# A change to a kernel

A Trainium2 kernel in Tile. Each change is traced through the code before it is run; then its result is given, and at the end why.

## The inputs

From the reference program:

~~~python
D_MODEL = 1024
BATCH = 1
SEQ = 512
DEPTH = 1
HEAD_DIM = 64
ROPE_DIM = HEAD_DIM // 4
ROPE_THETA = 500000.0
NORM_EPS = 1e-6
ATTN_SCALE = HEAD_DIM ** -0.5
NSA_HEADS = 8
NSA_GROUPS = 2
NSA_REP = NSA_HEADS // NSA_GROUPS
CMP_LEN = 32
CMP_STRIDE = 16
CMP_HIDDEN = 256
SEL_BLOCK = 64
SEL_TOPN = 8
WINDOW = 512
WIN_QBLOCK = 128
NSA_QCHUNK = 64
MOBA_HEADS = 8
MOBA_BLOCK = 256
MOBA_TOPK = 3
MOBA_QCHUNK = 16
PAD_MULT = 256
D_FF = ((-(-8 * D_MODEL // 3)) + 255) // 256 * 256
PLE_DIM = 256
IN_SPLITS = ((NSA_HEADS * HEAD_DIM,) + (NSA_GROUPS * HEAD_DIM,) * 6 + (3 * NSA_HEADS,)
             + (MOBA_HEADS * HEAD_DIM,) * 3 + (D_MODEL, D_MODEL))
IN_COLS = sum(IN_SPLITS)
IN_CUTS = tuple(int(c) for c in np.cumsum(IN_SPLITS)[:-1])
kernel_name = 'hybrid_nsa_moba_swiglu_ple'
_drawn_inputs = setup_inputs
def setup_inputs(seed: int = 0) -> dict:
    key = jax.random.key(seed)
    ks = jax.random.split(key, 25)
    def normal(k, shape, scale):
        return jax.random.normal(k, shape, jnp.float32) * scale
    def gain(k, n):
        return 1.0 + 0.1 * jax.random.normal(k, (DEPTH, n), jnp.float32)
    L, dh = DEPTH, HEAD_DIM
    nsa_w, moba_w = NSA_HEADS * dh, MOBA_HEADS * dh
    return {
        'x': normal(ks[0], (BATCH, SEQ, D_MODEL), 1.0),
        'p': normal(ks[1], (DEPTH, BATCH, SEQ, PLE_DIM), 1.0),
        'positions': jnp.tile(jnp.arange(SEQ, dtype=jnp.int32)[None, :], (BATCH, 1)),
        'g_mix': gain(ks[2], D_MODEL),
        'w_in': normal(ks[3], (L, D_MODEL, IN_COLS), D_MODEL ** -0.5),
        'nsa_q_gain': gain(ks[4], dh),
        'nsa_kc_gain': gain(ks[5], dh),
        'nsa_ks_gain': gain(ks[6], dh),
        'nsa_kw_gain': gain(ks[7], dh),
        'nsa_pe_k': normal(ks[8], (L, CMP_LEN, dh), 0.1),
        'nsa_pe_v': normal(ks[9], (L, CMP_LEN, dh), 0.1),
        'nsa_ck_w1': normal(ks[10], (L, CMP_LEN * dh, CMP_HIDDEN), (CMP_LEN * dh) ** -0.5),
        'nsa_ck_w2': normal(ks[11], (L, CMP_HIDDEN, dh), CMP_HIDDEN ** -0.5),
        'nsa_cv_w1': normal(ks[12], (L, CMP_LEN * dh, CMP_HIDDEN), (CMP_LEN * dh) ** -0.5),
        'nsa_cv_w2': normal(ks[13], (L, CMP_HIDDEN, dh), CMP_HIDDEN ** -0.5),
        'moba_q_gain': gain(ks[14], dh),
        'moba_k_gain': gain(ks[15], dh),
        'w_up_nsa': normal(ks[16], (L, nsa_w, D_MODEL), nsa_w ** -0.5),
        'w_up_moba': normal(ks[17], (L, moba_w, D_MODEL), moba_w ** -0.5),
        'w_out': normal(ks[18], (L, D_MODEL, D_MODEL), D_MODEL ** -0.5),
        'g_ffn': gain(ks[19], D_MODEL),
        'w_ffn_in': normal(ks[20], (L, D_MODEL, 2 * D_FF), D_MODEL ** -0.5),
        'w_ffn_out': normal(ks[21], (L, D_FF, D_MODEL), D_FF ** -0.5),
        'g_ple': gain(ks[22], D_MODEL),
        'w_ple_gate': normal(ks[23], (L, D_MODEL, D_MODEL), D_MODEL ** -0.5),
        'w_ple_proj': normal(ks[24], (L, PLE_DIM, D_MODEL), PLE_DIM ** -0.5),
    }
def setup_inputs(seed=0):
    import zlib
    import numpy as np
    out = dict(_drawn_inputs(seed))
    spreads = {}
    factors = {'nsa_q_gain': 7.878,
     'nsa_kc_gain': 8.0,
     'nsa_ks_gain': 8.0,
     'nsa_kw_gain': 8.0,
     'nsa_pe_k': 8.0,
     'nsa_pe_v': 4.021,
     'moba_q_gain': 7.311,
     'moba_k_gain': 7.804,
     'g_ple': 3.466}
    for name, (base, spread) in spreads.items():
        noise = np.random.default_rng([zlib.crc32(name.encode()), seed]).standard_normal(out[name].shape)
        drawn = base * np.exp(spread * noise) if base else spread * noise
        out[name] = __import__('jax').numpy.asarray(drawn.astype(out[name].dtype))
    for name, factor in factors.items():
        out[name] = (out[name] * factor).astype(out[name].dtype)
    return out
~~~

## The kernel

This version passes the check below. Parts that the changes do not touch are left out, as marked.

~~~python
from contextlib import ExitStack, nullcontext
import numpy as np
import concourse.bass as bass
import concourse.tile as tile
from concourse import mybir
from concourse._compat import with_exitstack
from concourse.masks import make_identity
F32 = mybir.dt.float32
F32R = mybir.dt.float32r
I32 = mybir.dt.int32
AF = mybir.ActivationFunctionType
OP = mybir.AluOpType
AX = mybir.AxisListType
PSUM = bass.MemoryType.PSUM
S = 512
D = 1024
KT = D // 128
QT = S // 128
DH = 64
DFF = 2816
NF = DFF // 128
HF = NF // 2
FQ = HF * 512
NP = NF // 2
IQ = NP * 1024
I_SUMS = [(i * 2048, min(IQ, (i + 1) * 2048)) for i in range(6)]
I_NAMES = ("g11", "g12", "s1", "s2", "s3", "s4", "g22")
I_SRC = dict(s2=("s1", "g11"), s4=("s2", "g12"))
PG_ORDER = ("p11", "p12", "ps1", "ps2", "ps3", "ps4", "p22")
W_ORDER = ("w11", "ws1", "ws4", "ws2", "ws3", "w12", "w22")
IN_ORDER = [(nm, p) for nms, ps_ in ((("g11", "g12"), (0, 1)), (("s1",), (0, 1)), (("s2", "s3", "s4", "g22"), (0, 1))) for p in ps_ for nm in nms]
IN_ORDER += [(nm, p) for p in range(2, NP) for nm in ("g11", "s1", "s2", "g12", "s3", "s4", "g22")]
F_ORDER = ("f11", "f12", "fs2", "fs1", "fs3", "fs4", "f22")
EPS = 1e-6
NCMP = 32
CH = 256
BIG = 1.0e30
WARM = 10
BIG_BUFS = 33
FILL_RATE = (0.95, 0.65, 80)
BEFORE_UM = 3
SCALE = "vvva"
INV_FREQ = [float.fromhex(v) for v in (
    "0x1.0000000000000p+0", "0x1.8d275e0000000p-3", "0x1.3411900000000p-5", "0x1.ddee9c0000000p-8",
    "0x1.72ba440000000p-10", "0x1.1f91f00000000p-12", "0x1.be21880000000p-15", "0x1.5a0f4e0000000p-17")]
def split_two_pi():
    from fractions import Fraction
    rest = Fraction(6283185307179586476925286766559, 10 ** 30)
    parts = []
    for _ in range(6):
        e = 0
        while rest * 2 ** e < 32:
            e += 1
        q = int(rest * 2 ** e)
        parts.append(float(Fraction(q, 2 ** e)))
        rest -= Fraction(q, 2 ** e)
    return parts
class Weights:
    def __init__(self, nc, tc, pool, units):
        self.nc, self.tc, self.pool, self.units = nc, tc, pool, units
        self.last = None
        self.raw, self.done, self.kept = {}, {}, {}
        self.n_raw = self.n_split = self.n_get = 0
        self.depth = 2
    def load(self, upto):
        while self.n_raw < min(upto, len(self.units)):
            i = self.n_raw
            self.n_raw += 1
            key, src, n, how = self.unit(i)
            if src is None:
                continue
            make = self.other if how.get("apart") else self.raw_tile
            t = make(f"wr{i}")
            for a, b in self.pieces(i, n):
                with self.tc.issue_after(self.last) if self.last else nullcontext():
                    self.last = self.nc.sync.dma_start(t[:, a:b], src[:, a:b]).ins
            self.raw[i] = t
    def unit(self, i):
        u = self.units[i]
        return u if len(u) == 4 else (*u, {})
    def raw_tile(self, name):
        return self.pool.tile([128, 1024], F32, name=name, tag="wr", bufs=3)
    def half_tiles(self, i):
        return [self.pool.tile([128, 1024], F32R, name=f"w{x}{i}", tag=f"w{x}", bufs=4) for x in "hl"]
    def pieces(self, i, n):
        return [(0, n // 2), (n // 2, n)] if i == 0 else [(0, n)]
    def parts(self):
        i = self.n_split
        self.load(i + 1)
        self.n_split += 1
        key, src, n, how = self.unit(i)
        if src is None:
            t, more = (self.kept.pop(k) for k in how["sum"])
            self.nc.vector.tensor_tensor(t[:, :n], t[:, :n], more[:, :n], op=OP.add)
        else:
            t = self.raw.pop(i)
        if how.get("keep"):
            self.kept[key] = t
        h, l = how["tiles"](i) if "tiles" in how else self.half_tiles(i)
        self.done[i] = (h, l)
        for a, b in self.pieces(i, n):
# ... lines 102 to 104 left out
    def split(self, upto):
        while self.n_split < min(upto, len(self.units)):
            run(self.parts())
    def ahead(self):
        self.split(self.n_get + 2)
    def get(self, key):
        i = self.n_get
        assert self.units[i][0] == key, (self.units[i][0], key)
        self.n_get += 1
        self.split(i + self.depth)
        self.load(i + 6)
        return self.done.pop(i)
def run(gen):
    for _ in gen:
        pass
def weave(main, side, ratio=1.0, later=None, turn=0):
    acc, alive = 0.0, True
    for n, _ in enumerate(main):
        acc += ratio if later is None or n < turn else later
        while acc >= 1.0 and alive:
            acc -= 1.0
            try:
# ... lines 127 to 132 left out
def delay(gen, n):
    for _ in range(n):
        yield
    yield from gen
def chain(*gens):
    for g in gens:
        yield from g
def ordered(pattern, **gens):
    for c in pattern:
        if c != ".":
            next(gens[c], None)
        yield
    for g in gens.values():
        run(g)
def steps(gen, n):
    for _ in range(n):
        next(gen, None)
class Slabs:
    def __init__(self, make, name, dt=F32R):
        self.make, self.name, self.dt, self.tiles = make, name, dt, {}
    def tile(self, i):
        if i not in self.tiles:
            self.tiles[i] = self.make(f"{self.name}{i}", self.dt)
        return self.tiles[i]
    def __getitem__(self, k):
        return self.tile(k // 2)[:, k % 2, :]
@with_exitstack
def hybrid_kernel(ctx: ExitStack, tc: tile.TileContext, a, out):
    nc = tc.nc
    cp = ctx.enter_context(tc.tile_pool(name="cp", bufs=1))
    big = ctx.enter_context(tc.tile_pool(name="big", bufs=BIG_BUFS))
    wp = ctx.enter_context(tc.tile_pool(name="wp", bufs=3))
    pp = ctx.enter_context(tc.tile_pool(name="pp", bufs=3))
    sp = ctx.enter_context(tc.tile_pool(name="sp", bufs=5))
    ps = ctx.enter_context(tc.tile_pool(name="ps", bufs=1, space=PSUM))
    dp = ctx.enter_context(tc.tile_pool(name="dp", bufs=1, space=bass.MemoryType.DRAM))
    V, A, G, T = nc.vector, nc.scalar, nc.gpsimd, nc.tensor
    fs = {nm: dp.tile([128, FQ], F32, name=nm) for nm in ("fs1", "fs2", "fs3", "fs4")}
    gs = {nm: dp.tile([128, IQ], F32, name=nm) for nm in ("gs1", "gs3")}
    gs.update({nm: dp.tile([128, 2112], F32, name=nm)[:, :2048] for nm in ("gs2", "gs4")})
    wsd = {nm: dp.tile([128, 2112], F32, name=nm)[:, :2048] for nm in ("ws1", "ws2", "ws3", "ws4")}
    pgd = {nm: dp.tile([128, 2112], F32, name=nm)[:, :2048] for nm in ("ps1", "ps2", "ps3", "ps4")}
    ppd = [dp.tile([128, 512], F32, name=f"ppd{i}") for i in range(QT)]
    def t4(name, dt=F32R):
        return big.tile([128, 2, 512], dt, name=name, tag="t4")
    def flat(t):
        return t.rearrange("p a b -> p (a b)")
    def slabs(name, dt=F32R):
        return Slabs(t4, name, dt)
    def t2(name, dt=F32):
        return sp.tile([128, 512], dt, name=name, tag="t2", bufs=6)
    def t5(name, dt=F32):
        return pp.tile([128, 1280], dt, name=name, tag="t5")
    def bank(name, tag, dt=F32):
        return ps.tile([128, 512], dt, name=name, tag=tag, bufs=2)
    def four(name, tags):
        return [bank(f"{name}{t}", tags[t // 2]) for t in range(QT)]
    def small(name, shape, dt=F32, bufs=2):
        return sp.tile(shape, dt, name=name, tag=name.rstrip("0123456789_"), bufs=bufs)
    def mixed(*names):
        for i in range(4):
            for nm in names:
                yield (nm, i), a[nm][i], {"cb": 512, "cc": 560}.get(nm, 1024), dict(apart=nm in ("k1","cb","v1","cc"))
    in_big = dict(tiles=lambda i: [flat(t4(f"w{x}{i}")) for x in "hl"])
    units = [*mixed("qm")]
    units += [(("kvc", i), a["kvc"][i], 1024) for i in range(2)]
    units += [*mixed("km", "k1"), *mixed("cb"), *mixed("v1", "qn"), *mixed("cc"), *mixed("vm")]
    units += [(("ga", i), a["ga"][i], 1024) for i in (*range(8, 16), *range(BEFORE_UM))]
    units += [(("um", i), a["um"][i], 1024) for i in range(4)]
    units += [(("ga", i), a["ga"][i], 1024) for i in range(BEFORE_UM, 8)]
    units += [(("un", i), a["un"][i], 1024) for i in range(4)]
    for nm in W_ORDER:
        src = wsd[nm] if nm in wsd else a[nm]
        units += [((nm, i), src[:, i * 1024:i * 1024 + 1024], 1024, dict(in_big if nm in ("w11", "ws1") else {}, apart=i == 1)) for i in range(2)]
    units.append((("pj", 0), a["pj"][0], 1024))
    for nm, p in IN_ORDER:
        if nm in I_SRC and p > 1:
            units.append(((nm, p), None, 1024, dict(sum=[(k, p) for k in I_SRC[nm]], keep=nm == "s2")))
        else:
            src = a[nm] if nm[0] == "g" else gs["g" + nm]
            how = dict(keep=nm in ("g11", "s1", "g12"), apart=nm in ("s1", "g12")) if p > 1 else dict(apart=p == 1)
            units.append(((nm, p), src[:, p * 1024:(p + 1) * 1024], 1024, how))
    for nm in F_ORDER:
        src = fs[nm] if nm in fs else a[nm]
        for i in range(6):
            n = 1024 if i < 5 else FQ - 5120
            units.append(((nm, i), src[:, i * 1024:i * 1024 + n], n, dict(apart=i % 2 == 1)))
    for nm in PG_ORDER:
        src = pgd[nm] if nm in pgd else a[nm]
        if nm == "ps1":
            units.append((("pj", 1), a["pj"][1], 1024))
        units += [((nm, i), src[:, i * 1024:i * 1024 + 1024], 1024, dict(in_big if nm in ("p11", "p12") else {}, apart=i == 1)) for i in range(2)]
    W = Weights(nc, tc, wp, units)
    W.other = lambda name: t5(name)[:, :1024]
    warm = cp.tile([128, 1], F32, name="warm")
    V.memset(warm, 0.0)
    A.activation(warm, warm, AF.Sin)
    gv = cp.tile([128, 3, KT], F32, name="gv")
    A.dma_start(gv, a["gv"])
    pos_i = cp.tile([128, 5], I32, name="pos_i")
# ... lines 233 to 235 left out
    def norm_split(src, gain, h, l):
        return (A.activation(h, src, AF.Copy, scale=gain).ins,
                V.scalar_tensor_tensor(l, src, gain, h.bitcast(F32), op0=OP.mult, op1=OP.subtract).ins)
    ssum = cp.tile([128, 512], F32, name="ssum")
    def add_square(src, first):
        if first:
            A.activation(ssum, src, AF.Square)
        else:
            q = t2("sqx")
            A.activation(q, src, AF.Square)
            G.tensor_tensor(ssum, ssum, q, op=OP.add)
    ones = cp.tile([128, 128], F32, name="ones")
    V.memset(ones, 1.0)
    wb = bank("warm", "v")
    for _ in range(WARM):
        T.matmul(wb[:, 0:128], ones, ones, start=True, stop=True)
# ... lines 252 to 263 left out
    sq = cp.tile([128, QT], F32, name="sq")
# ... lines 265 to 267 left out
    hg = cp.tile([128, 6, 16], F32, name="hg")
    nc.sync.dma_start(hg, a["hg"].rearrange("(o h) d -> o h d", o=1).broadcast_to([128, 6, 16]))
    kg = cp.tile([128, 6], F32, name="kg")
    nc.sync.dma_start(kg[0:64], a["hgT"])
    pe = cp.tile([128, 2, 16], F32, name="pe")
    nc.sync.dma_start(pe, a["pe"])
    ident = cp.tile([128, 128], F32, name="ident")
    make_identity(nc, ident)
    identr = cp.tile([128, 128], F32R, name="identr")
    V.tensor_copy(identr, ident)
    pos_sum = cp.tile([64, 64], F32, name="pos_sum")
    V.tensor_copy(pos_sum, ident[0:64, 0:64])
    G.affine_select(pos_sum, pos_sum, pattern=[[0, 64]], base=-31, channel_multiplier=1,
                    compare_op=OP.not_equal, fill=1.0)
    half_neg = cp.tile([128, 32], F32, name="half_neg")
    V.memset(half_neg, -0.5)
    big_mask = cp.tile([128, 512], F32, name="big_mask")
    G.memset(big_mask, 0.0)
    G.affine_select(big_mask[:, 384:512], big_mask[:, 384:512], pattern=[[-1, 128]], base=0,
                    channel_multiplier=1, compare_op=OP.is_ge, fill=BIG)
    cmp_one = cp.tile([128, 1, NCMP], F32, name="cmp_one")
    cmp_big = cp.tile([128, QT, NCMP], F32, name="cmp_big")
    G.memset(cmp_one, 1.0)
    G.memset(cmp_big, 0.0)
    for t, f in ((cmp_one, 0.0), (cmp_big, BIG)):
        G.affine_select(t, t, pattern=[[128, t.shape[1]], [-16, NCMP]], base=-31, channel_multiplier=1,
                        compare_op=OP.is_ge, fill=f)
    cs2 = cp.tile([128, 5, 16], F32, name="cs2")
    sn2 = cp.tile([128, 5, 16], F32, name="sn2")
    def rope_tables():
# ... lines 298 to 311 left out
        pi = 3.1415925
        V.tensor_scalar(ang, ang, pi, -pi, op0=OP.min, op1=OP.max)
        ab = small("rb_", [128, 5, 8], bufs=1)
        V.scalar_tensor_tensor(ab, ang, -1.0, ang, op0=OP.mult, op1=OP.max)
# ... lines 316 to 320 left out
    def rms_stats(name, tags="ss", sums=None):
# ... lines 322 to 327 left out
        rn = cp.tile([128, QT], F32, name=name + "rn")
        G.tensor_tensor(rn, ms, half_neg[:, :QT], op=OP.pow)
        rhn = cp.tile([128, QT], F32, name=name + "rh")
# ... lines 331 to 336 left out
        rb = cp.tile([128, 512], F32, name="rb", tag="rb", bufs=1)
        V.tensor_copy(rb, c)
        return rb, rn, rhn
    def natural(nm, n, banks):
        for u in range(4):
            wh, wl = W.get((nm, u))
# ... lines 343 to 354 left out
    def tmm(o, wh, wl, j, h, l, start, stop):
        sl = slice(j * 128, (j + 1) * 128)
        with tc.issue_after(anchors[-1]) if anchors else nullcontext():
            T.matmul(o, wh[:, sl], h, start=start, stop=False)
            T.matmul(o, wh[:, sl], l, start=False, stop=False)
            T.matmul(o, wl[:, sl], h, start=False, stop=stop)
    def ttile(key, o):
        wh, wl = W.get(key)
        for kt in range(KT):
            tmm(o, wh, wl, kt, xh[kt], xl[kt], kt == 0, kt == KT - 1)
            yield
# ... lines 366 to 391 left out
        def rope(g, t0):
            m = g.shape[1]
            e4 = g[p].rearrange("p k (h d) -> p k h d", d=DH)
            w = t2("rope")[p]
            ra = w[:, 0:m * nh * 16].rearrange("p (k h d) -> p k h d", k=m, d=16)
            rc = w[:, 256:256 + m * nh * 16].rearrange("p (k h d) -> p k h d", k=m, d=16)
            tb = lambda t: t.unsqueeze(2).to_broadcast([np_, m, nh, t.shape[2]])
            G.tensor_tensor(ra, e4[:, :, :, 0:16], tb(ct[p, t0:t0 + m]), op=OP.mult)
            G.tensor_tensor(rc[:, :, :, 0:8], e4[:, :, :, 8:16], tb(st[p, t0:t0 + m, 0:8]), op=OP.mult)
            G.tensor_tensor(rc[:, :, :, 8:16], e4[:, :, :, 0:8], tb(st[p, t0:t0 + m, 8:16]), op=OP.mult)
            marks.append(G.tensor_tensor(e4[:, :, :, 0:16], ra, rc, op=OP.add).ins)
# ... lines 403 to 409 left out
    def split_turned(src, hl, gain):
        g = None if gain is None else gain[src[1]]
        x, hi, lo = src[0], hl[src[1]], hl[slice(64, 128) if src[1].start == 0 else slice(0, 64)]
        if g is None:
            A.activation(hi, x, AF.Copy)
            V.tensor_sub(lo, x, hi.bitcast(F32))
        else:
            A.activation(hi, x, AF.Copy, scale=g)
            V.scalar_tensor_tensor(lo, x, g, hi.bitcast(F32), op0=OP.mult, op1=OP.subtract)
    def turned(parts, tag, dst, gain):
        b = bank("tb", tag)
        for t, x in enumerate(parts):
            T.transpose(b[:, tts(t)], x, ident)
        for i in range(2):
            half = slice(64 * i, 64 * i + 64)
            split_turned((b[half], half), dst[:, i], gain)
    swaps = {}
    def swap(src, name, queue):
        if name not in swaps:
            t = swaps[name] = t4("k2" + name)
            queue.dma_start(t[0:64].bitcast(F32), src[64:128].bitcast(F32))
            queue.dma_start(t[64:128].bitcast(F32), src[0:64].bitcast(F32))
    def put_v(src, rn, dst):
        v = src.rearrange("p (h d) -> p h d", d=DH)
        A.activation(dst[:, :, 0:DH], v, AF.Copy, scale=rn)
        V.scalar_tensor_tensor(dst[:, :, DH:128], v, rn, dst[:, :, 0:DH].bitcast(F32), op0=OP.mult, op1=OP.subtract)
    def norm_heads(nm, banks, tables):
        W.ahead()
        es = [t4(f"{nm}e{i}", F32) for i in range(2)]
        return es, head_norm(banks, 8, 128, es, rn0, 0, tables)
    def finish(rest):
        for f in rest:
            f()
            yield
    def heads(es, dst, tags, gain):
        for n in range(4):
            turned([es[t // 2][:, t % 2, n * 128:(n + 1) * 128] for t in range(QT)], tags[n % len(tags)], dst.tile(n), gain)
            yield
# ... lines 448 to 459 left out
    r20 = cp.tile([128, QT], F32, name="r20")
# ... lines 461 to 464 left out
    def gain_tables(i, t0=0, n=QT):
        c, s = (cp.tile([128, n, 16], F32, name=f"g{x}{i}") for x in "cs")
        for o, t, j in ((c, cs2, 0), (s[:, :, 0:8], sn2[:, :, 0:8], 8), (s[:, :, 8:16], sn2[:, :, 8:16], 0)):
            w = o.shape[2]
            G.tensor_tensor(o, t[:, t0:t0 + n], hg[:, i, j:j + w].unsqueeze(1).to_broadcast([128, n, w]), op=OP.mult)
        tables[i] = c, s
    gain_tables(4)
    run(nat)
    QM, KM, QN = slabs("QM"), slabs("KM"), slabs("QN")
# ... lines 474 to 477 left out
    XX = {}
    pes = cp.tile([128, 2, 2, 16], F32R, name="pes")
# ... lines 480 to 509 left out
    GT = slabs("GT", F32)
    def gates(i0, i1, tag="a"):
        for i in range(i0, i1):
            o = bank("ga", tag)
            yield from ttile(("ga", i), o)
            z = GT[i]
            V.tensor_tensor(z, o, rb0, op=OP.mult)
            A.activation(z, z, AF.Tanh)
    KN = [t4(f"KN{i}") for i in range(2)]
    VNt = [t4(f"VN{i}") for i in range(2)]
    VN = [flat(t).rearrange("p (k g d) -> p k g d", k=QT, g=2) for t in VNt]
    ginv = cp.tile([128, QT, 24], F32, name="ginv")
    def kv_chunk(banks, i, gi, tag):
        W.ahead()
        for tt in range(QT):
# ... lines 525 to 535 left out
        def rest():
            split = head_norm([raw[:, tt] for tt in range(QT)], 2, 128, [e], rn0, 0, tables[gi])[0]
            yield
            split()
            yield
            turned([e[:, tt] for tt in range(QT)], tag, KN[i], kg[:, gi:gi + 1])
            yield
# ... lines 543 to 559 left out
    KC = cp.tile([128, 2, 64], F32R, name="KC")
    KCv = KC.rearrange("p g (e c) -> p g e c", e=2)
    VC = flat(t4("VC")).rearrange("p (h d) -> p h d", d=128)
    MI = flat(t4("MI"))
# ... lines 564 to 613 left out
    PC = {}
# ... lines 615 to 652 left out
    def beside(nat, ahead, after, side, wait):
        side = delay(side, wait)
        for u in range(4):
            steps(ahead, 2 + u // 3)
            for _ in range(4):
                next(nat)
                next(side, None)
            steps(after, 2)
        run(chain(nat, after))
        return side
    def transfer(dst, src, **kw):
        with tc.issue_after(marks[-1]):
            G.dma_start(dst, src, **kw)
    def wo_sums():
        for dst, base in (("ws1", "w21"), ("ws2", "w11"), ("ws3", "w21"), ("ws4", "w12")):
            transfer(wsd[dst], a[base])
            yield
        for dst, more in (("ws1", "w22"), ("ws3", "w11"), ("ws2", "ws1"), ("ws4", "ws2")):
            transfer(wsd[dst], wsd[more] if more in wsd else a[more], accum_op=OP.add)
            yield
# ... lines 673 to 691 left out
    for i in range(2):
        swap(KM.tile(i), f"M{i}", nc.sync)
    kn = kv_chunk(cc_b, 1, 3, "a")
    side = ordered("khkhchch.c......kss.ss.ss.s.s", c=cmp_kv(1, "v", "a"), h=qn_h, k=kn, s=cmp_scores())
    def finish_head(pv, h, dst, ybuf):
        tmp = t2("yt")
        A.activation(tmp[0:64], pv[64:128], AF.Copy)
        if h % 2 == 0:
            ybuf[0] = t2("yf")
        y = ybuf[0]
        V.tensor_tensor(y[64 * (h % 2):64 * (h % 2) + 64], pv[0:64], tmp[0:64], op=OP.add)
        if h % 2:
            A.activation(dst[0][h // 2], y, AF.Copy)
            V.tensor_sub(dst[1][h // 2], y, dst[0][h // 2].bitcast(F32))
    mark = cp.tile([128, 24], F32, name="mark")
    P_OFF = [0, 128, 384, 768]
    def attention(jobs):
# ... lines 709 to 758 left out
        def apply(job, st, kb):
            if job["first"] and kb == 0:
                pv[0] = bank("pv", "v")
            o = pv[0][:, kb * 128:]
            cols = slice(st["off", kb], st["off", kb] + S - kb * 128)
            T.matmul(o, job["v"](kb), st.pop(("ph", kb))[:, cols], start=job["first"] and kb == 0, stop=False)
            if kb == 2 and job["last"] and job["cmp"] is not None:
                vc, pc = job["cmp"][0], PC[job["cmp"][1]]
                T.matmul(pv[0], vc, pc[:, 0, :], start=False, stop=False)
                T.matmul(pv[0], vc, pc[:, 1, :], start=False, stop=False)
            T.matmul(o, job["v"](kb), st.pop(("pl", kb))[:, cols], start=False, stop=job["last"] and kb == 2)
        def last_apply(x):
            apply(*x, 2)
            if x[0]["last"]:
                finish_head(pv[0], x[0]["h"], x[0]["dst"], ybuf)
        for i in range(len(jobs) + 2):
            cur = None
            if i < len(jobs):
# ... lines 777 to 779 left out
                k1, k2 = jobs[i]["k"]()
                cur = (jobs[i], {"p": t5("p"), "k1": k1, "k2": k2, "m": small("am_", [128, QT]),
                                 "s": small("as_", [128, QT])})
                score(*cur, (3,))
# ... lines 784 to 809 left out
    YM, YN = [slabs("YMh"), slabs("YMl")], [slabs("YNh"), slabs("YNl")]
    def k_of(src, name, j):
        return lambda: swap(src(), name, A), lambda: (src()[:, j, :], swaps[name][:, j, :])
    jobs = []
    for h in range(8):
        i, hh = divmod(h, 4)
        prep, k = k_of(lambda h=h: KM.tile(h // 2), f"M{h // 2}", h % 2)
        jobs.append(dict(h=h, first=True, last=True, q=QM[h], prep=prep, k=k, dst=YM, gate=None, cmp=None,
                         v=lambda kb, i=i, hh=hh: VM[i][kb // 2][:, kb % 2, hh]))
    for h in range(8):
        g = h // 4
        for kind in range(2):
            prep, k = k_of(lambda kind=kind: KN[kind], f"N{kind}", g)
            jobs.append(dict(h=h, first=kind == 0, last=kind == 1, q=QN[h], prep=prep, k=k, dst=YN,
                             gate=ginv[:, :, 3 * h + 1 + kind], cmp=(VC[:, h, :], g),
                             v=lambda kb, kind=kind, g=g: VN[kind][:, kb, g, :]))
    def up(nm, Y, done):
        for i in range(4):
            wh, wl = W.get((nm, i))
            os = []
            for j in range(2):
                o = bank(nm + "o", "a")
                os.append(o)
                for kt in range(4):
                    tmm(o, wh, wl, j * 4 + kt, Y[0][kt], Y[1][kt], kt == 0, kt == 3)
                    yield
                done(2 * i + j, o)
    def up_moba_done(o, b):
        t = GT[8 + o]
        V.scalar_tensor_tensor(t, t, 1.0, b, op0=OP.add, op1=OP.mult)
    VMt = [[t4(f"VM{i}{k}") for k in range(2)] for i in range(2)]
    VM = [[flat(VMt[i][k]).rearrange("p (k h d) -> p k h d", k=2, d=128) for k in range(2)] for i in range(2)]
# ... lines 842 to 849 left out
            for i in range(2):
                put_v(vm_b[tt][:, i * 256:(i + 1) * 256], rn0[:, tt:tt + 1], VM[i][tt // 2][:, tt % 2])
    run(nat)
    def in_sums():
        for i, (c0, c1) in enumerate(I_SUMS):
            c = slice(c0, c1)
            for dst in ("gs1", "gs3"):
                transfer(gs[dst][:, c], a["g21"][:, c])
                yield
            for dst, more in (("gs1", "g22"), ("gs3", "g11")):
                transfer(gs[dst][:, c], a[more][:, c], accum_op=OP.add)
                yield
            if i < 2:
                next(wo_side)
                yield
            if i == 0:
                for dst, base, more in (("gs2", "g11", "gs1"), ("gs4", "g12", "gs2")):
                    transfer(gs[dst], a[base][:, c])
                    yield
                    transfer(gs[dst], gs[more][:, c], accum_op=OP.add)
                    yield
        for dst, base in PG_SUMS:
            transfer(pgd[dst], a[base])
            yield
    PG_SUMS = (("ps1", "p21"), ("ps3", "p21"), ("ps2", "p11"), ("ps4", "p12"))
    def pg_more():
        for dst, more in (("ps1", "p22"), ("ps3", "p11"), ("ps2", "ps1"), ("ps4", "ps2")):
            transfer(pgd[dst], pgd[more] if more in pgd else a[more], accum_op=OP.add)
            yield
    def out_sums():
        parts = [slice(i * HF * 128, (i + 1) * HF * 128) for i in range(4)]
        for dst, base in (("fs1", "f21"), ("fs2", "f11"), ("fs3", "f21"), ("fs4", "f12")):
            for c in parts:
                transfer(fs[dst][:, c], a[base][:, c])
                yield
        for dst, more in (("fs1", "f22"), ("fs2", "fs1"), ("fs3", "f11"), ("fs4", "fs2")):
            for c in parts:
                transfer(fs[dst][:, c], (fs[more] if more in fs else a[more])[:, c], accum_op=OP.add)
                yield
    fill = chain(gates(8, 16), gates(0, BEFORE_UM), up("um", YM, up_moba_done), gates(BEFORE_UM, 8))
# ... lines 890 to 893 left out
    def up_nsa_done(o, b):
        ta, tb = GT[o], GT[8 + o]
        V.scalar_tensor_tensor(ta, ta, 1.0, b, op0=OP.add, op1=OP.mult)
        (V if o > 5 else G).tensor_tensor(ta, ta, tb, op=OP.add)
    def m_block(k, c):
        return [GT.tile(2 * k + i)[:, :, 256 - 256 * c:512 - 256 * c] for i in range(2)]
    def halves(t):
        t4_ = t.rearrange("p (k n) -> p k n", k=4)
        return [t4_[:, 0:2], t4_[:, 2:4]]
    mo = {}
    def split_m(nm, src):
        h, l = mo[nm] = [flat(t4(f"m{nm}{x}")) for x in "hl"]
        if isinstance(src, list):
            for x, xh_, xl_ in zip(src, halves(h), halves(l)):
                A.activation(xh_, x, AF.Copy)
                V.tensor_sub(xl_, x, xh_.bitcast(F32))
        else:
            A.activation(h, src, AF.Copy)
            V.tensor_sub(l, src, h.bitcast(F32))
    for i in range(4):
        wh, wl = W.get(("un", i))
        os = [bank("uno", "ab"[j]) for j in range(2)]
        for kts in ((range(3), range(3, 4)) if i == 0 else (range(4),)):
            for j in range(2):
# ... lines 918 to 932 left out
    def ple_load(i):
        pin = t4(f"pin{i}", F32)
        A.dma_start(pin, a["pT"].rearrange("k p t -> p k t"))
        return pin
    def ple_input(i, pin):
        h, l = t4(f"PIh{i}"), t4(f"PIl{i}")
        A.activation(h, pin, AF.Copy)
        V.tensor_sub(l, pin, h.bitcast(F32))
        return h, l
    seen = set()
    def mm(o, b, sth, stl, mh, ml, stop):
        T.matmul(o, sth, mh, start=b.name not in seen, stop=False, skip_group_check=True)
        seen.add(b.name)
        T.matmul(o, sth, ml, start=False, stop=False, skip_group_check=True)
        return T.matmul(o, stl, mh, start=False, stop=stop, skip_group_check=True).ins
    def normed(c, name):
        ss, rn = (small(f"{nm}_", [128, 2]) for nm in ("xs", "xr"))
        xs = [flat(t4(f"{name}{tt}", F32)) for tt in (2 * c, 2 * c + 1)]
        for i in range(2):
            A.activation(xs[i], X2[2 * c + i], AF.Square, accum_out=ss[:, i:i + 1])
        V.tensor_scalar(ss, ss, 1.0 / D, EPS, op0=OP.mult, op1=OP.add)
        G.tensor_tensor(rn, ss, half_neg[:, :2], op=OP.pow)
        for i in range(2):
            A.activation(xs[i], X2[2 * c + i], AF.Copy, scale=rn[:, i:i + 1])
        return xs
    def turned_x(xs, tag, put, us=range(4)):
        for u in us:
            b = bank("tx", tag)
            for j in range(2):
                for i in range(2):
                    end = T.transpose(b[:, j * 256 + i * 128:j * 256 + i * 128 + 128],
                                      xs[i][:, (2 * u + j) * 128:(2 * u + j) * 128 + 128], ident)
            for j in range(2):
                put(2 * u + j, b[:, j * 256:j * 256 + 256])
        return end.ins
    COPIED = ("ws1", "ws2")
    WX, WY, WZ = ([bank(f"w{t}{i}", t) for i in range(2)] for t in "sva")
    turn_end, adds = [], []
    def block_product(nm, hl, banks, done, between=None, parts=1):
        ws = [W.get((nm, u)) for u in range(2)]
        h, l = hl
        for t in range(2):
            n = 512 // (parts if t else 1)
            for o in range(0, 512, n):
# ... lines 977 to 986 left out
                done(t, slice(o, o + n))
    def wo_product(nm, x, banks, done, between=None, late=False):
        def add(t, _):
            b = banks[t]
            if nm in COPIED:
                b = t2("wk")
                A.activation(b, banks[t], AF.Copy)
            for row, c, scale in done:
                add_x(b, 2 * (1 - c) + t, row, scale, late)
        block_product(nm, mo[x], banks, add, between)
        if not late:
            run_adds()
    def add_x(b, tt, row, scale, late):
        x = X2[tt][:, row * 512:(row + 1) * 512]
        f = lambda: V.scalar_tensor_tensor(x, b, scale, x, op0=OP.mult, op1=OP.add)
        adds.append(f) if late else f()
    def run_adds():
        while adds:
            adds.pop(0)()
# ... lines 1006 to 1010 left out
    for t, x, y in zip(halves(mt2), m11, m12):
        V.scalar_tensor_tensor(t, x, -1.0, y, op0=OP.mult, op1=OP.subtract)
    split_m("t2", mt2)
    wo_product("w11", "11", WX, [(0, 0, 0.5)], late=True)
    split_m("t3", m12)
# ... lines 1016 to 1020 left out
    split_m("t4", m21)
    wo_product("ws2", "t2", WX, [(0, 1, 0.5)])
    PI = ple_input(0, ple_load(0))
    wo_product("ws3", "t3", WX, [(1, 1, -0.5)])
    B = [[None, None] for k in range(2)]
    op = {}
    def split_x(nm, src):
        h, l = op[nm] = [flat(t4(f"x{nm}{x}")) for x in "hl"]
        A.activation(h, src, AF.Copy)
        V.tensor_sub(l, src, h.bitcast(F32))
    def put_b(blocks, name, gain, c):
        def put(kt, src):
            if kt % 4 == 0:
                blocks[kt // 4][c] = flat(t4(f"{name}{kt // 4}{c}", F32))
            o, g = blocks[kt // 4][c][:, kt % 4 * 256:kt % 4 * 256 + 256], gv[:, gain, kt:kt + 1]
            if gain == 1 and c == 0 and kt % 2:
                V.tensor_scalar(o, src, g, None, op0=OP.mult)
            else:
                A.activation(o, src, AF.Copy, scale=g)
        return put
    xs = [normed(0, "xs"), None]
    wo_product("w12", "21", WY, [(0, 0, 0.5)])
    def turn(i, us):
        with tc.issue_after(turn_end.pop()):
            turn_end.append(turned_x(xs[i], "b", put_b(B, "B", 1, i), us))
    wo_product("w22", "t4", WX, [(1, 0, -0.5)], (0, lambda: turn(0, (0, 1))))
    xs[1] = normed(1, "xs")
    turn(0, (2, 3))
    split_x("11", B[0][0])
    split_x("21", B[1][0])
    def pj_tile(n, w, tt, b):
        for kt in range(2):
            mh, ml = (x[:, kt * 512:(kt + 1) * 512] for x in w)
            with tc.issue_after(turn_end.pop()) if turn_end else nullcontext():
                end = mm(b, b, *(x[:, kt, tts(tt)] for x in PI), mh, ml, kt == 1)
        return end
    wpj = W.get(("pj", 0))
    for tt in range(QT):
        b = bank("pjb", "va"[tt % 2])
        turn_end.append(pj_tile(0, wpj, tt, b))
        t = t2("pps")
        V.tensor_copy(t, b)
        G.dma_start(ppd[tt], t)
    def x_sums(B, p=""):
        t1x, t2x = (flat(t4(f"x{p}{nm}", F32)) for nm in ("t1", "t2"))
        V.tensor_tensor(t1x, B[0][0], B[0][1], op=OP.subtract)
        split_x(p + "t1", t1x)
        if p:
            split_x(p + "22", B[1][1])
        V.tensor_tensor(B[0][1], B[1][1], B[0][1], op=OP.subtract)
        V.scalar_tensor_tensor(t2x, B[0][0], -1.0, B[0][1], op0=OP.mult, op1=OP.subtract)
        split_x(p + "t2", t2x)
        split_x(p + "t3", B[0][1])
        if not p:
            split_x("22", B[1][1])
        V.scalar_tensor_tensor(B[1][0], t2x, -1.0, B[1][0], op0=OP.mult, op1=OP.subtract)
        split_x(p + "t4", B[1][0])
    HB = {}
    def hb(c, j):
        if (c, j) not in HB:
            HB[c, j] = flat(t4(f"H{c}{j}", F32))
        return HB[c, j]
    cols = lambda j: slice(0, 1024 if j < 2 else (HF - 8) * 256)
    ops = {nm: [] for nm in F_ORDER}
    def split_op(nm, src):
        j = len(ops[nm])
        h, l = (flat(t4(f"{nm}{x}{j}")) for x in "hl")
        c = cols(j)
        A.activation(h[:, c], src[:, c], AF.Copy)
        V.tensor_sub(l[:, c], src[:, c], h[:, c].bitcast(F32))
        ops[nm].append((h, l))
    def in_product(key, p, b, nm):
        w = W.get((key, p))
        h, l = op[nm]
        for q in range(2):
            for kt in range(4):
                wh, wl = (x[:, (q * 4 + kt) * 128:(q * 4 + kt) * 128 + 128] for x in w)
                xh, xl = (x[:, kt * 256:kt * 256 + 256] for x in (h, l))
                o = b[:, q * 256:q * 256 + 256]
                with tc.issue_after(turn_end.pop()) if turn_end else nullcontext():
                    T.matmul(o, wh, xh, start=b.name not in seen, stop=False, skip_group_check=True)
                seen.add(b.name)
                T.matmul(o, wh, xl, start=False, stop=False, skip_group_check=True)
                end = T.matmul(o, wl, xh, start=False, stop=kt == 3, skip_group_check=True).ins
        return end
    def copied(b, name):
        t = t2(name)
        A.activation(t, b, AF.Copy)
        return t
    def gated(g, b):
        th = t2("th")
        V.tensor_tensor(g, g, b, op=OP.add)
        A.activation(th, g, AF.Tanh, scale=0.5)
        V.scalar_tensor_tensor(g, th, 1.0, g, op0=OP.add, op1=OP.mult)
        return g
    def put_h(c, p, z, u):
        if p == 5:
            for q in range(2):
                V.tensor_tensor(hb(f"{q + 1}{c}", 2)[:, 512:768], z[:, q * 256:q * 256 + 256], u[:, q * 256:q * 256 + 256], op=OP.mult)
        else:
            r, kt = divmod(2 * (p if p < 5 else p - 6), 10)
            r = p // 6
            V.tensor_tensor(hb(f"{r + 1}{c}", kt // 4)[:, kt % 4 * 256:kt % 4 * 256 + 512], z, u, op=OP.mult)
    sums = chain(out_sums(), pg_more())
    mark2 = cp.tile([128, NP], F32, name="mark2")
    half = dict(zip(I_NAMES, "11 21 t1 t2 t3 22 t4".split()))
    banks, kept = {}, {}
    for i, (nm, p) in enumerate(IN_ORDER):
        if nm == "g11":
            banks[p] = [bank("fx", "s"), None, None]
        X = banks[p][0]
        if nm in ("g12", "s1"):
            j = 1 if nm == "g12" else 2
            banks[p][j] = bank("f" + "xyz"[j], "sva"[j])
        Y, Z = banks[p][1:]
        end = in_product(nm, p, dict(g12=Y, s1=Z, s4=Z).get(nm, X), half[nm])
        if i < 4:
            turn_end.append(end)
        if i in (0, 1):
            turn(1, (2 * i, 2 * i + 1))
        if i == 1:
            x_sums(B)
        if nm in ("g11", "s1", "s2"):
            kept[nm, p] = copied(Z if nm == "s1" else X, "k" + nm)
        elif nm == "g12":
            kept["gl", p] = gated(kept["g11", p], Y)
        elif nm == "s3":
            uh = kept["s1", p]
            V.tensor_tensor(uh, X, uh, op=OP.add)
        elif nm == "s4":
            gh = gated(kept["s2", p], Z)
            put_h(2, p, gh, uh)
        elif nm == "g22":
            put_h(1, p, kept["gl", p], X)
            marks.append(G.tensor_copy(mark2[:, p:p + 1], gh[:, 0:1]).ins)
            steps(sums, 4)
            if p == 8:
                split_op("f11", hb("11", 0))
    for j in (1, 2):
# ... lines 1160 to 1164 left out
    def first(j):
        c = cols(j)
        b11, b12, b22 = (hb(nm, j)[:, c] for nm in ("11", "12", "22"))
        T1[j], T2[j] = (flat(t4(f"T{x}{j}", F32)) for x in "12")
        V.tensor_tensor(T1[j][:, c], b11, b12, op=OP.subtract)
        V.tensor_tensor(b12, b22, b12, op=OP.subtract)
        V.scalar_tensor_tensor(T2[j][:, c], b11, -1.0, b12, op0=OP.mult, op1=OP.subtract)
        split_op("fs2", T2[j])
    def last(j):
        b21 = hb("21", j)[:, cols(j)]
        V.scalar_tensor_tensor(b21, T2[j][:, cols(j)], -1.0, b21, op0=OP.mult, op1=OP.subtract)
    prepare = [lambda j=j: first(j) for j in range(3)]
    prepare += [lambda j=j: split_op("fs1", T1[j]) for j in range(3)]
    prepare += [lambda j=j: split_op("fs3", hb("12", j)) for j in range(3)]
    prepare += [lambda j=j: split_op("fs4", hb("22", j)) for j in range(3)]
    prepare += [lambda: None] * 5
    prepare += [lambda j=j: last(j) for j in range(3)]
    prepare += [lambda j=j: split_op("f22", hb("21", j)) for j in range(3)]
    FX, FY, FZ = ([bank(f"f{t}{i}", t) for i in range(2)] for t in "sva")
    def product(nm, banks, beside=()):
        beside = list(beside)
        for u in range(6):
            w = W.get((nm, u))
            if u > 2 and beside:
                beside.pop(0)()
            if u and prepare:
                prepare.pop(0)()
            for j in range(2 if u < 5 else 1):
                kt = 2 * u + j
                mh, ml = (x[:, j * 512:(j + 1) * 512] for x in w)
                for t in range(2):
                    h, l = (x[:, kt % 4 * 256 + t * 128:kt % 4 * 256 + t * 128 + 128] for x in ops[nm][kt // 4])
                    mm(banks[t], banks[t], h, l, mh, ml, kt == HF - 1)
    def add_to(row, c, banks, scale):
        for t in range(2):
            x = X2[2 * c + t][:, row * 512:(row + 1) * 512]
            V.scalar_tensor_tensor(x, banks[t], scale, x, op0=OP.mult, op1=OP.add)
    product("f11", FX)
    add_to(0, 0, FX, -0.5)
# ... lines 1204 to 1212 left out
    PI = ple_input(1, pin)
# ... lines 1214 to 1217 left out
    def turn_x3(us):
        turned_x(x3, "b", put_b(D3, "D", 2, 0), us)
        split_x(f"p{us[0] // 2 + 1}1", D3[us[0] // 2][0])
    last = W.n_get + 10
    product("f22", FX, [lambda: (W.split(last - 2), turn_x3((0, 1))), lambda: (turn_x3((2, 3)), W.split(last))])
    add_to(1, 0, FX, 0.5)
    x3 = normed(0, "x3s")
    PP = [flat(t4(f"PP{tt}", F32)) for tt in range(QT)]
    for tt in (2, 3, 0, 1):
        nc.sync.dma_start(PP[tt][:, 0:512], ppd[tt])
    PX, PY = ([bank(f"p{t}{i}", t) for i in range(2)] for t in "vs")
    kept = {}
    def keep(nm, banks):
        t4_ = kept[nm] = t4(nm, F32)
        return lambda t, _: A.activation(t4_[:, t, :], banks[t], AF.Copy)
    def gate(row, c, src, sign):
        def f(t, s_):
            tt = 2 * (1 - c) + t
            z, y = t2("pz"), t2("po")
            o = slice(row * 512 + s_.start, row * 512 + s_.stop)
            A.activation(z[:, s_], src(t)[:, s_], AF.Tanh, scale=0.5 * sign)
            V.scalar_tensor_tensor(z[:, s_], z[:, s_], 1.0, PP[tt][:, o], op0=OP.add, op1=OP.mult)
            V.scalar_tensor_tensor(y[:, s_], z[:, s_], 0.5, X2[tt][:, o], op0=OP.mult, op1=OP.add)
            nc.sync.dma_start(out[tts(tt), o], y[:, s_])
        return f
    gates_ = []
    def run_gates():
        while gates_:
            gates_.pop(0)()
    def joined(nm, banks, row, c, sign):
        def f(t, s_):
            x = kept[nm][:, t, :]
            V.tensor_tensor(x, x, banks[t], op=OP.add)
            gates_.append(lambda: gate(row, c, lambda t: kept[nm][:, t, :], sign)(t, s_))
        return f
    def turn_last(us):
        with tc.issue_after(turn_end.pop()):
            turn_end.append(turned_x(x3, "b", put_b(D3, "D", 2, 1), us))
# ... lines 1256 to 1264 left out
    PZ = [bank(f"pa{i}", "a") for i in range(2)]
# ... lines 1266 to 1273 left out
def layout(i):
    f = lambda t: np.ascontiguousarray(t)
    c = f
    def nat(w):
        n = w.shape[1]
        return f(w.reshape(4, 2, 128, n).transpose(0, 2, 1, 3).reshape(4, 128, 2 * n))
    def tra(w):
        k, m = w.shape
        return f(w.reshape(k // 128, 128, m // 128, 128).transpose(2, 1, 0, 3).reshape(m // 128, 128, k))
    def grp(t, n):
        m, p, k = t.shape
        return f(t.reshape(m // n, n, p, k).transpose(0, 2, 1, 3).reshape(m // n, p, n * k))
# ... lines 1286 to 1294 left out
    pos5 = np.concatenate([pos.reshape(QT, 128).T, np.tile(pos[cend], 4)[:, None]], axis=1)
    hg = np.concatenate([i[n] for n in ("nsa_q_gain", "nsa_kc_gain", "nsa_ks_gain", "nsa_kw_gain",
                                        "moba_q_gain", "moba_k_gain")], axis=0)
    def pet(p):
        return p[0].reshape(16, 2, DH).transpose(1, 2, 0).reshape(128, 16)
# ... lines 1300 to 1327 left out
def kernel(**inputs):
    import concourse.bacc as bacc
    from concourse.bass_utils import run_bass_kernel_spmd
    arrays = layout({k: np.asarray(v) for k, v in inputs.items()})
    nc = bacc.Bacc("TRN2", target_bir_lowering=False, num_devices=1, dynamic_dma_scratch_size=1024)
    args = {k: nc.dram_tensor(k, v.shape, mybir.dt.from_np(v.dtype), kind="ExternalInput").ap()
            for k, v in arrays.items()}
    out = nc.dram_tensor("out", (S, D), F32, kind="ExternalOutput").ap()
    with tile.TileContext(nc, schedule_with_timeline_sim=True) as tc:
        hybrid_kernel(tc, args, out)
    r = run_bass_kernel_spmd(nc, [arrays], core_ids=[0])
    return np.asarray(r.results[0]["out"]).reshape(1, S, D)
~~~

## The check

Each version is built for the chip and then run in the instruction-level simulator with its race detector on. The run must end, and the outputs must be finite and agree with the reference within bounds. A version can fail by a data race, a semaphore race, a deadlock, NaN or inf, wrong values, a read of memory that it has not written, or a refusal by the build. The simulator fills memory that was never written with NaN and refuses most reads of bytes that still belong to an earlier tile. Tile gives a tile its slot at its first write; tiles of one tag take their slots in the order in which the code first writes them, while other ready work may be reordered; a deadlock over slots is found when the kernel is built.

## Change 1, to the kernel above

~~~diff
--- before.py
+++ after.py
@@ -28,8 +28,11 @@
 I_SRC = dict(s2=("s1", "g11"), s4=("s2", "g12"))
 PG_ORDER = ("p11", "p12", "ps1", "ps2", "ps3", "ps4", "p22")
 W_ORDER = ("w11", "ws1", "ws4", "ws2", "ws3", "w12", "w22")
-IN_ORDER = [(nm, p) for nms, ps_ in ((("g11", "g12"), (0, 1)), (("s1",), (0, 1)), (("s2", "s3", "s4", "g22"), (0, 1))) for p in ps_ for nm in nms]
-IN_ORDER += [(nm, p) for p in range(2, NP) for nm in ("g11", "s1", "s2", "g12", "s3", "s4", "g22")]
+EARLY = 3
+IN_ORDER = [(nm, p) for p in range(EARLY) for nm in ("g11", "g12")] + [("s1", 0), ("s1", 1)]
+IN_ORDER += [(nm, p) for p in range(2) for nm in ("s2", "s3", "s4", "g22")]
+IN_ORDER += [(nm, 2) for nm in ("s1", "s2", "s3", "s4", "g22")]
+IN_ORDER += [(nm, p) for p in range(EARLY, NP) for nm in ("g11", "s1", "s2", "g12", "s3", "s4", "g22")]
 F_ORDER = ("f11", "f12", "fs2", "fs1", "fs3", "fs4", "f22")
 EPS = 1e-6
 NCMP = 32
@@ -169,7 +172,7 @@
     V, A, G, T = nc.vector, nc.scalar, nc.gpsimd, nc.tensor
     fs = {nm: dp.tile([128, FQ], F32, name=nm) for nm in ("fs1", "fs2", "fs3", "fs4")}
     gs = {nm: dp.tile([128, IQ], F32, name=nm) for nm in ("gs1", "gs3")}
-    gs.update({nm: dp.tile([128, 2112], F32, name=nm)[:, :2048] for nm in ("gs2", "gs4")})
+    gs.update({nm: dp.tile([128, EARLY * 1024 + 64], F32, name=nm)[:, :EARLY * 1024] for nm in ("gs2", "gs4")})
     wsd = {nm: dp.tile([128, 2112], F32, name=nm)[:, :2048] for nm in ("ws1", "ws2", "ws3", "ws4")}
     pgd = {nm: dp.tile([128, 2112], F32, name=nm)[:, :2048] for nm in ("ps1", "ps2", "ps3", "ps4")}
     ppd = [dp.tile([128, 512], F32, name=f"ppd{i}") for i in range(QT)]
@@ -206,11 +209,11 @@
         units += [((nm, i), src[:, i * 1024:i * 1024 + 1024], 1024, dict(in_big if nm in ("w11", "ws1") else {}, apart=i == 1)) for i in range(2)]
     units.append((("pj", 0), a["pj"][0], 1024))
     for nm, p in IN_ORDER:
-        if nm in I_SRC and p > 1:
+        if nm in I_SRC and p >= EARLY:
             units.append(((nm, p), None, 1024, dict(sum=[(k, p) for k in I_SRC[nm]], keep=nm == "s2")))
         else:
             src = a[nm] if nm[0] == "g" else gs["g" + nm]
-            how = dict(keep=nm in ("g11", "s1", "g12"), apart=nm in ("s1", "g12")) if p > 1 else dict(apart=p == 1)
+            how = dict(keep=nm in ("g11", "s1", "g12"), apart=nm in ("s1", "g12")) if p >= EARLY else dict(apart=p == 1)
             units.append(((nm, p), src[:, p * 1024:(p + 1) * 1024], 1024, how))
     for nm in F_ORDER:
         src = fs[nm] if nm in fs else a[nm]
@@ -862,11 +865,12 @@
             if i < 2:
                 next(wo_side)
                 yield
-            if i == 0:
+            if i < 2:
+                c = slice(c0, min(c1, EARLY * 1024))
                 for dst, base, more in (("gs2", "g11", "gs1"), ("gs4", "g12", "gs2")):
-                    transfer(gs[dst], a[base][:, c])
+                    transfer(gs[dst][:, c], a[base][:, c])
                     yield
-                    transfer(gs[dst], gs[more][:, c], accum_op=OP.add)
+                    transfer(gs[dst][:, c], gs[more][:, c], accum_op=OP.add)
                     yield
         for dst, base in PG_SUMS:
             transfer(pgd[dst], a[base])
@@ -1127,7 +1131,7 @@
     banks, kept = {}, {}
     for i, (nm, p) in enumerate(IN_ORDER):
         if nm == "g11":
-            banks[p] = [bank("fx", "s"), None, None]
+            banks[p] = [bank("fx", "b" if p == 2 else "s"), None, None]
         X = banks[p][0]
         if nm in ("g12", "s1"):
             j = 1 if nm == "g12" else 2
~~~

### Trace

1. The hunks in order.
 - Constants: `EARLY = 3`. `IN_ORDER` becomes g11,g12 for p=0,1,2; s1 for 0 and 1; s2,s3,s4,g22 for 0 and for 1; s1,s2,s3,s4,g22 for 2; then seven names for each p from 3 to 10.
 - DRAM: `gs2` and `gs4` grow from 2112 to 3136 columns and are viewed as 3072.
 - Units: the boundary between a loaded and a summed unit moves from p>1 to p>=3.
 - `in_sums`: the gs2/gs4 transfers run for i=0 and i=1, over column slices.
 - Product loop: X for p=2 takes PSUM tag "b" instead of "s".
 - Not in the diff but loaded by it: tag "t2" (SBUF), and PSUM tags "v" and "a".

2. DRAM sums. At i=0, c is 0:2048, and min(2048, 3072)=2048. At i=1, c0=2048, c1=4096, so c becomes 2048:3072, which is 1024 columns. `gs1[:, 2048:3072]` was written by the i=1 trip before `c` is rebound. gs2 gets g11 + gs1 and gs4 gets g12 + gs2, each written under that name before it is read. The widest read is p=2, `src[:, 2048:3072]`, inside the 3072 view. At i=2 and later the branch is skipped. How far `in_sums` is run before its readers rests partly on omitted lines, now with four more yields. That is not decided here.

3. Units against gets. `units` is built by walking `IN_ORDER`, and the product loop walks the same list, so the key assert in `get` holds. For p=2 nothing is kept, and s2 and s4 are loaded from gs2 and gs4. For p=3, s2 sums (s1,3) and (g11,3), both kept. s4 sums (s2,3) and (g12,3), kept as well. The first summed unit finds its operands.

4. PSUM tag "s", 2 banks. X0 and X1 stay live until (g22,0) and (g22,1). X3 is the next "s" bank, first written at (g11,3), after both have ended. Without the "b" change X2 would have been a third live "s" bank, so the change closes that.

5. PSUM tag "b", 2 banks. `turn(1, (0, 1))` at i=0 and `turn(1, (2, 3))` at i=1 write four "tx" banks, each read by its `put` calls. X2 is first written at i=4, in code order after them. No other "b" bank is created in this loop; `turn_x3` comes after it. Space is available.

6. PSUM tags "v" and "a". Y is used only by g12 and read by `gated` and nothing later, so Y2 can take Y0's bank. Z0 and Z1 run from s1 to s4. Z2 is first written at (s1,2), after (s4,1). Two banks are enough for each tag.

7. Tag "t2" is shared by `copied` and by `th` in `gated`: `sp.tile([128, 512], dt, name=name, tag="t2", bufs=6)`. Does the longer head of g11/g12 pairs still fit? Walk the loop:
 - (g11,0): `copied` writes A0. (g12,0): `gated(kept["g11", p], Y)` works in place on A0 with a temporary th. `kept["gl", 0]` is A0, which is read by `put_h(1, p, kept["gl", p], X)` at (g22,0). Live after: 1.
 - (g11,1),(g12,1): A1 likewise, held to (g22,1). Live: 2.
 - (g11,2),(g12,2): A2, held to (g22,2), which comes after everything of p=0 and p=1. Live: 3.
 - (s1,0): copy S0, held until `put_h(2, p, gh, uh)` at (s4,0). Live: 4.
 - (s1,1): copy S1, held until (s4,1). Live: 5.
 - (s2,0): copy G0. Live: 6.
 - (s3,0): `V.tensor_tensor(uh, X, uh, op=OP.add)` works in place on S0 and frees nothing.
 - (s4,0): `gated(kept["s2", p], Z)` calls `th = t2("th")` and writes it with `A.activation(th, g, AF.Tanh, scale=0.5)`. That is a seventh slot.

8. Can one of the six be released before that write?
 - G0 is the input of the tanh and of the following `scalar_tensor_tensor(g, th, ...)`, and is read again by put_h and by the mark2 copy.
 - S0 is read by `put_h(2, 0, gh, uh)`, which needs gh after th.
 - A0 is read at (g22,0). Its product accumulates into X0 and is independent of th, so could that read run first and free A0? The read itself, `put_h(1, ...)`, needs X0 complete and writes `hb("11", 0)`; neither depends on th.

9. Step 8 leaves A0 as the one possible escape, so it is followed further. (g22,0) accumulates in X0 after s2 and s3. The s3 read by V into uh does not use th. The matmuls of (g22,0) depend on weights, the split operand `op["t4"]` and X0, and not on th. However, the TensorE work of (g22,0) and V's put_h(1) are later in code than the blocked tanh on ScalarE. Their weight splits come from `W.get` by way of `parts`, whose omitted lines use some engine. On the VectorE side, the stalled `scalar_tensor_tensor(g, th, 1.0, g)` is merely not ready, and other ready work may be reordered around it. So A0's release before th is conceivable only if the scheduler hoists that whole chain past an instruction waiting for a slot.

10. Does the tile order stop the hoist? The `hb("11", 0)` write has its own tag "t4". `hb("21", 0)` is first written by `put_h(2, 0, ...)` at (s4,0), which waits for th. `hb("11", 0)` is first written by `put_h(1, 0, ...)` at (g22,0), later in code and with the same tag "t4". Tiles of one tag are first written in code order, so `hb("11", 0)` cannot get its slot before `hb("21", 0)`. The chain closes: th waits for A0's release, A0's reader waits for `hb("11", 0)`'s turn, that waits for `hb("21", 0)`, and that waits for gh, which waits for th. The others are no help: A1 and A2 have readers later still, which write t4 tiles after this one or in the same slab, and S1's reader needs the gh of p=1, whose (s2,1) copy and th are `t2` tiles first written after this th.

11. Count for the old order: A0, A1, S0, S1, G0 and th make exactly 6, which fits `bufs=6`. The new order adds A2, giving 7. The constant was at its edge and was not raised.

12. Remaining places. `steps(sums, 4)`, mark2 and the `gh` read at g22 keep their pairing, since s4 of the same p precedes g22 in every group. `turn_end` handling for i<4 is unchanged in form.

13. Weighing. DRAM slices, unit order and PSUM tags hold in the printed lines. The t2 tag needs seven live tiles at (s4,0) with six slots, and its only early release is blocked by the t4 first-write order. It does not depend on timing, so the build should find a deadlock over slots before anything is simulated.

Verdict before the run: it deadlocks (chance of passing: 4 in 100).

### Result

The version deadlocked.

~~~text
DeadlockException: Deadlock detected!
Tile th_5073 (needed by I-5075, InstActivation from kernel.py::1117) is waiting for a slot of tag 't2' of pool 'sp' (bufs=6); all of that tag's slots are held by kg11_4700, kg11_4809, kg11_4877, ks1_4945, ks1_4978, ks2_5010.
Tile wh93_5344 (needed by I-5346, InstActivation from kernel.py::105) is waiting for a slot of tag 'wh' of pool 'wp' (bufs=4); all of that tag's slots are held by wh86_5116, wh88_5179, wh91_5283, wh92_5315.
Tile wr100_5454 (needed by I-5455, InstDMACopy from kernel.py::79) is waiting for a slot of tag 'wr' of pool 'wp' (bufs=3); all of that tag's slots are held by wr93_5218, wr94_5255, wr98_5384.
If the tiles on a line above must be live at the same time, raise bufs= for their tag or give some of them another tag.
  line 1340, in kernel: with tile.TileContext(nc, schedule_with_timeline_sim=True) as tc:
~~~

## Trying a fix

Steps 7, 10 and 11 found it: `th_5073` is the seventh `t2` tile beside `kg11` three times, `ks1` twice and `ks2`. The `wh93` and `wr100` lines are likely the stalled weight pipeline. The (g11,2) copy needs storage outside `t2`; `ssum` matches its shape and adds no space.

~~~diff
--- before.py
+++ after.py
@@ -1108,6 +1108,6 @@
                 end = T.matmul(o, wl, xh, start=False, stop=kt == 3, skip_group_check=True).ins
         return end
-    def copied(b, name):
-        t = t2(name)
+    def copied(b, name, t=None):
+        t = t2(name) if t is None else t
         A.activation(t, b, AF.Copy)
         return t
@@ -1146,5 +1146,5 @@
             x_sums(B)
         if nm in ("g11", "s1", "s2"):
-            kept[nm, p] = copied(Z if nm == "s1" else X, "k" + nm)
+            kept[nm, p] = copied(Z if nm == "s1" else X, "k" + nm, ssum if (nm, p) == ("g11", 2) else None)
         elif nm == "g12":
             kept["gl", p] = gated(kept["g11", p], Y)
~~~

At (s4,0), tag `t2` holds A0, A1, S0, S1, G0 and `th`: six of six. A2 stays in `ssum` until (g22,2), and Tile orders its write after the earlier uses. The new risk is a left-out later reader of the old sums in `ssum`, which is unlikely. The four extra yields of `in_sums` might leave gs2 or gs4 incomplete before their readers, a fault the deadlock would have hidden. A pass is likelier than not. Chance of passing: 76 in 100.

The patched version passed the check.

The run confirms that moving the (g11,2) copy out of `t2` clears the deadlock and that the enlarged sums give right values in the check; the patched version was not run on a chip. The patch cures the fault and keeps the whole early order. Whether left-out lines read `ssum` later was a guess, and the pass shows no harm. The literal `("g11", 2)`, like `p == 2` in the bank choice, fits `EARLY = 3` alone.

## Why change 1 failed

A tile waits until a slot of its tag is released, and tiles of one tag are first written in code order. The first rule comes from the message, the second from the check's description. Before the change, (g11,2) came after (s4,0) and (s4,1), so two early g11 copies fitted beside the s1 and s2 copies and the temporary of `gated`.

On a chip. The build stops while the instructions are being ordered, so no program exists and nothing reaches a chip.

The trace in hindsight. The forecast was right, for the real cause. Step 7 decided it, and step 11's old count of six also recounts correctly.

Step 10, which the try cites, is false where it says "`hb("21", 0)` is first written by `put_h(2, 0, ...)`". The code has `hb(f"{r + 1}{c}", kt // 4)` with r=0 and c=2, so the tile is `hb("12", 0)`. The first-write order argument holds with that name.

Step 9 left open whether the whole g22 chain could be hoisted. Its last link was not: the message lists `kg11_4700`, the first g11 copy, as still held. Counted along `units`, (g22,0) is unit 84, and `wh84` is not among the held `wh` tiles although later ones are, so its matmuls were ordered ahead and only the read in `put_h` stayed blocked. Step 2 left the progress of `in_sums` undecided on omitted lines; the patched version, which keeps those sums, settles it for the check.

To carry over. When a loop order is changed so that one more group starts early, count the live tiles of every shared tag at the widest point, SBUF scratch as well as PSUM banks, and include the temporary taken inside a helper such as `gated`. Then check whether the reader that would free a slot needs the waiting tile, directly or through the first-write order of another tag.
